# A change to a kernel

A Trainium2 kernel in raw Bass. Each change is traced through the code before it is run; then its result is given, and at the end why.

## The inputs

From the reference program:

~~~python
D_MODEL = 1024
BATCH = 1
SEQ = 256
DEPTH = 2
N_A_LAYERS = DEPTH // 2
N_B_LAYERS = DEPTH - N_A_LAYERS
N_DENSE = (DEPTH + 1) // 2
N_MOE = DEPTH // 2
CONV_K = 31
N_HEADS = 16
HEAD_DIM = D_MODEL // N_HEADS
MOBA_BLOCK = 256
MOBA_TOPK = 3
Q_CHUNK = 32
D_FF = ((8 * D_MODEL // 3 + 255) // 256) * 256
N_EXPERTS = 8
TOP_K_EXPERTS = 2
D_FF_EXPERT = 7 * D_MODEL // 2
ALPHA = (2.0 * DEPTH) ** 0.25
BETA = (8.0 * DEPTH) ** -0.25
LN_EPS = 1e-5
NEG_INF = -1e30
ADA_INIT = 0.5
DEPTH_2 = 1
CHUNK = 64
N_PREV_CHUNKS = 8
BAND = (N_PREV_CHUNKS + 1) * CHUNK
HEAD_DIM_2 = 64
N_HEADS_ATTN = 8
N_HEADS_RWKV = 8
D_ATTN = N_HEADS_ATTN * HEAD_DIM_2
D_RWKV = N_HEADS_RWKV * HEAD_DIM_2
REL_CLIP = 128
DECAY_LORA = 64
AAA_LORA = 64
MV_LORA = 32
GATE_LORA = 160
N_GROUPS = 4
EXPERTS_PER_GROUP = 8
N_EXPERTS_2 = N_GROUPS * EXPERTS_PER_GROUP
TOP_K_IN_GROUP = 2
D_EXPERT = 256
D_PLE = 256
DEEPNORM_ALPHA = (2 * DEPTH_2) ** 0.25
DEEPNORM_BETA = (8 * DEPTH_2) ** -0.25
Q0 = 0
def setup_inputs(seed=0):
    out = dict(first_inputs(seed))
    for name, value in second_inputs(seed + 1).items():
        if name != "x":
            out[name + "_2"] = value
    return out
def setup_inputs(seed=0):
    import zlib
    import numpy as np
    out = dict(_drawn_inputs(seed))
    spreads = {}
    factors = {'ada_b': 3.056,
     'conv_in_b': 4.486,
     'conv_dw_b': 4.397,
     'conv_norm_b': 5.362,
     'conv_out_b': 3.159,
     'kv_ada_b': 4.901,
     'router_b': 2.863,
     'rel_bias_2': 36.92,
     'decay_up_2': 7.658,
     'aaa_base_2': 6.919,
     'k_k_2': 54.183,
     'k_a_2': 8.0,
     'r_k_2': 3.43,
     'gn_g_2': 29.677,
     'gn_b_2': 38.956,
     'router_grp_bias_2': 8.0,
     'router_exp_bias_2': 21.713,
     'w_branch_attn_2': 2.682}
    for name, (base, spread) in spreads.items():
        noise = np.random.default_rng([zlib.crc32(name.encode()), seed]).standard_normal(out[name].shape)
        drawn = base * np.exp(spread * noise) if base else spread * noise
        out[name] = jnp.asarray(drawn.astype(out[name].dtype))
    for name, factor in factors.items():
        out[name] = (out[name] * factor).astype(out[name].dtype)
    return out
~~~

## The kernel

This version passes the check below. Parts that the changes do not touch are left out, as marked.

~~~python
import math
from contextlib import ExitStack
import concourse.bass as bass
from concourse import mybir
F32 = mybir.dt.float32
F32R = mybir.dt.float32r
I32 = mybir.dt.int32
ALU = mybir.AluOpType
ACT = mybir.ActivationFunctionType
AX = mybir.AxisListType.X
P = 128
UNIT = 2048
PE_BLOCKS = 3
SLOTS = 128
RAW, SPLIT = 6, 3
# ... lines 16 to 36 left out
        self.t, self.eng, self.name = tally, eng, name
        self.stage = "start"
        self.last = None
    def tick(self, label=None):
        name = f"{self.name} {self.stage}"
        self.t.count[name] = self.t.count.get(name, 0) + 1
        self.last = (name, self.t.count[name])
        if label:
            self.t.mark(label, *self.last)
        return self.t.sem(name)
    def own(self):
        return self.t.sem(self.last[0]), self.last[1]
# ... lines 49 to 71 left out
def block_pair(nc, A, out, known):
    D, S = 1024, A["x"].shape[1]
# ... lines 74 to 87 left out
    def add(key, w, c0, cols=256, kt=KT, split=True, r0=0):
# ... lines 89 to 181 left out
    with ExitStack() as ctx:
# ... lines 183 to 206 left out
        ident = sb("ident", [P, P])
# ... lines 208 to 221 left out
        before = sb("before", [P, P])
# ... lines 223 to 239 left out
        m_iu = sb("m_iu", [P, P])[:, :]
# ... lines 241 to 263 left out
        def take(pe, job, group="A"):
            i = T.rot.get(group, 0)
            T.rot[group] = i + 1
            b = GROUPS[group][i % len(GROUPS[group])]
            if T.occupant.get(b):
                pe.eng.wait_ge(*T.at("ev " + T.occupant[b]))
            T.occupant[b] = job
            T.banks[job] = b
            return bank[b]
# ... lines 273 to 296 left out
        m_su, m_sl16, m_d16 = (alibi[:, P * i:P * i + P] for i in range(3))
        m_o32, m_o64, m_d64 = prF[:, 1024:1152], prTF[:, 1024:1152], uF[:, 2048:2176]
        four = lambda t: t.rearrange("p (i n) -> p i n", i=4)
        bc4 = lambda m: m.unsqueeze(1).to_broadcast([P, 4, P])
        rt_, kt_, bt_, at_ = tA[:, 0:4, :], tA[:, 4:8, :], tC[:, 4:8, :], tD[:, 0:4, :]
# ... lines 302 to 305 left out
        XA = by_h(flat(tB)[:, 0:1024]), XA2[:, :, :]
        ArbT = by_h(uF[:, 0:1024]), ArbT2[:, :, :]
        ArkT = by_h(uF[:, 1024:2048]), ArkT2[:, :, :]
        ZV = ZV1, ZV2[:, :]
        rF = flat(relb)
        mS = (prF[:, 0:512], prTF[:, 0:512]), (rF[:, 0:512], rF[:, 512:1024])
        mAt = prF[:, 512:1024], rF[:, 1024:1536]
        mSt = prTF[:, 512:1024], rF[:, 1536:2048]
# ... lines 314 to 361 left out
        def attention(pe, name, heads, Q, K, V, between=None):
            mm = nc.tensor.matmul
            bank_o = {}
            for i in range(heads + 3):
                if i < heads:
                    h = i
                    b = take(pe, f"{name} s {h}")
                    k, r = h // 2, slice(64 * (h % 2), 64 * (h % 2) + 64)
                    pe.eng.wait_ge(*T.at(f"{name} qT {k // 2}"))
                    pe.eng.wait_ge(*T.at(f"{name} kT {k // 2}"))
                    mm(b[:, 0:P], Q[r, k, 0:P], K[r, k, 0:P], start=True, stop=True)
                    mm(b[:, P:3 * P], Q[r, k, P:S], K[r, k, :], start=True, stop=True).then_inc(pe.tick(f"mm {name} s {h}"), 1)
                if between:
                    between(i)
                if 2 <= i < heads + 2:
                    h = i - 2
                    b = take(pe, f"{name} pT {h}", "B")
                    pe.eng.wait_ge(*T.at(f"{name} p {h}"))
                    for c in range(3):
                        last = nc.tensor.transpose(b[:, c * P:(c + 1) * P], pr[:, h % 3, c * P:(c + 1) * P],
                                                   ident[:, :])
                    last.then_inc(pe.tick(f"mm {name} pT {h}"), 1)
                if i >= 3:
                    h = i - 3
                    k, r = h // 2, slice(64 * (h % 2), 64 * (h % 2) + 64)
                    if h % 2 == 0:
                        bank_o[k] = take(pe, f"{name} o {k}", "C")
                    b = bank_o[k]
                    pe.eng.wait_ge(*T.at(f"{name} pT {h}"))
                    pe.eng.wait_ge(*T.at(f"{name} v"))
                    hs = slice(64 * h, 64 * h + 64)
                    mm(b[r, 0:S], V[:, 0, hs], prT[:, h % 3, 0:2 * P], start=True, stop=False,
                       skip_group_check=True)
                    mm(b[r, P:S], V[:, 1, hs], prT[:, h % 3, 2 * P:3 * P], start=False, stop=True,
                               skip_group_check=True).then_inc(pe.tick(f"mm {name} o {h}"), 1)
        def rwkv_pe(pe):
            mm = nc.tensor.matmul
            pe.stage = "rwkv"
            def job(name, body, waits=(), group="A"):
                b = take(pe, name, group)
                for label in waits:
                    pe.eng.wait_ge(*T.at(label))
                body(b).then_inc(pe.tick("mm " + name), 1)
            def each(n, one):
                def body(b):
                    for i in range(n):
                        last = one(b, i)
                    return last
                return body
            pe.eng.wait_ge(*T.at("lora landed"))
            for j in range(2):
                blk = lambda w, i: w[:, (2 * j + i) * P:(2 * j + i + 1) * P]
                job(f"zw {j}", each(2, lambda b, i: mm(b[:, i * S:(i + 1) * S], blk(du[0:64, :], i),
                                                           tB[0:64, 7, :], start=True, stop=True)), ["tanh w"])
                job(f"za {j}", each(2, lambda b, i: mm(b[:, i * S:(i + 1) * S], blk(du[64:P, :], i),
                                                           tB[64:P, 4, :], start=True, stop=True)), ["mix 7"])
                def gate(b, i):
                    mm(b[:, i * S:(i + 1) * S], blk(gu1, i), tB[:, 5, :], start=True, stop=False)
                    return mm(b[:, i * S:(i + 1) * S], blk(gu2, i), tB[:, 6, :], start=False, stop=True)
                job(f"gg {j}", each(2, gate), ["sigmoid g"])
            pe.eng.wait_ge(*T.at("chunk masks"))
            for a in range(TT):
                job(f"vtok {a}", each(4, lambda b, i: nc.tensor.transpose(
                    b[:, i * P:(i + 1) * P], tB[:, i, a * P:(a + 1) * P], ident[:, :])), ["mix 7"])
            for name, tile, w in (("ss", lambda k: tC[:, k, :], "k squared"), ("rk", lambda k: tC[:, k, :], "r k")):
                for j in range(2):
                    job(f"{name} {j}", each(2, lambda b, i: mm(b[:, i * S:(i + 1) * S], m_d64,
                                                                   tile(2 * j + i), start=True, stop=True)), [w])
            pe.eng.wait_ge(*T.at("decayed"))
            f4 = lambda t: (lambda i: t[:, i * P:(i + 1) * P])
            def prod(l, rr):
                return each(4, lambda b, i: mm(b[:, i * P:(i + 1) * P], l(i), rr(i), start=True, stop=True))
            def tok(a):
                cs = slice(a * P, (a + 1) * P)
# ... lines 436 to 449 stand in the diff
                job(f"S2 {n} 0", prod(f4(mSt[q]), f4(mS[q][0])), group=f"q{q}")
                job(f"S2t {n} 0", prod(f4(mS[q][0]), f4(mSt[q])), group=f"q{q}")
            def zv(a, q):
                n = f"{a} {q}"
                pe.eng.wait_ge(*T.at(f"Mak {n}"))
                pe.eng.wait_ge(*T.at("Vtok"))
# ... lines 456 to 464 stand in the diff
                power = mS[q][(lev + 1) % 2]
                if lev < 2:
                    job(f"S2 {n} {lev + 1}", prod(f4(mSt[q]), f4(power)), group=f"q{q}")
                if lev < 1:
                    job(f"S2t {n} {lev + 1}", prod(f4(power), f4(mSt[q])), group=f"q{q}")
                pe.eng.wait_ge(*T.at(f"TX {n} {lev}"))
                job(f"XS {n} {lev}", prod(f4(power), lambda i: XA[a][:, 2 * i + q, :]), group=f"q{q}")
            def turn_x(a, q, o):
                n = f"{a} {q}"
                pe.eng.wait_ge(*T.at(f"TX {n} {3 + o}"))
                job(f"TR {n} {o}", each(4, lambda b, i: nc.tensor.transpose(
                    b[:, i * P:(i + 1) * P], XA[a][:, 2 * i + q, :], ident[:, :])), group=f"q{q}")
            def joined(a, q, o):
                n = f"{a} {q}"
                pe.eng.wait_ge(*T.at(f"off {n} {o}"))
                pe.eng.wait_ge(*T.at(f"ev TR {n} {o}"))
                job(f"Q {n} {o}", prod(f4(mSt[q]), f4(mT[q])), group=f"q{q}")
            def joined_x(a, q, o):
                n = f"{a} {q}"
                pe.eng.wait_ge(*T.at(f"ev Q {n} {o}"))
                job(f"XQ {n} {o}", prod(f4(mS[q][0]), lambda i: XA[a][:, 2 * i + q, :]), group=f"q{q}")
            by_chunk = lambda c: (slice(64 * (c % 2), 64 * (c % 2) + 64), slice(64 * c, 64 * c + 64))
            of_head = lambda h: (slice(64 * (h % 2), 64 * (h % 2) + 64), h // 2, slice(64 * h, 64 * h + 64))
            def state_p(c):
                b0, t64 = by_chunk(c)
                pe.eng.wait_ge(*T.at(f"S {c}"))
                b = [take(pe, f"P {c} {q}", f"q{q}") for q in range(2)]
                for h in range(HEADS2):
                    r, i, _ = of_head(h)
                    last = mm(b[h % 2][b0, 64 * i:64 * i + 64], at_[r, i, t64], Sc[r, i, :], start=True, stop=True)
                    if h >= HEADS2 - 2:
                        last.then_inc(pe.tick(f"mm P {c} {h % 2}"), 1)
            def state_u(c):
                b0, _ = by_chunk(c)
                a = c // 2
                if c % 2 == 0:
                    for q in range(2):
                        pe.eng.wait_ge(*T.at(f"TX {a} {q} 5"))
                        pe.eng.wait_ge(*T.at(f"ev ZV {a} {q}"))
                if c:
                    pe.eng.wait_ge(*T.at(f"P {c}"))
                src = Pm if c else ZV[0]
                job(f"U {c}", each(8, lambda b, h: mm(b[b0, 64 * h:64 * h + 64], XA[a][b0, h, b0],
                                                      src[b0, 64 * h:64 * h + 64], start=True, stop=True)), group="state")
            def state_s(c):
                b0, _ = by_chunk(c)
                a = c // 2
                pe.eng.wait_ge(*T.at(f"U {c}"))
                pe.eng.wait_ge(*T.at(f"tok {a}"))
                def body(b, h):
                    r, i, hs = of_head(h)
                    o = b[r, 64 * i:64 * i + 64]
                    mm(o, ktok[b0, hs], Vtok[b0, a, hs], start=True, stop=False, skip_group_check=True)
                    return mm(o, btok[b0, hs], U[b0, hs], start=False, stop=True, skip_group_check=True)
                job(f"S {c}", each(8, body), group="state")
            def out_block(a, h):
                return ps_y[a][64 * (h % 2):64 * (h % 2) + 64, (h // 2) * P:(h // 2 + 1) * P]
            ps_y = {}
            def y_v(a):
                ps_y[a] = take(pe, f"ys {a}", "y")
                for q in range(2):
                    pe.eng.wait_ge(*T.at(f"Ark {a} {q}"))
                for h in range(HEADS2):
                    mm(out_block(a, h), Vtok[:, a, 64 * h:64 * h + 64], ArkT[a][:, h, :], start=h < 2, stop=False,
                       skip_group_check=True)
            def y_s(c):
                _, t64 = by_chunk(c)
                a = c // 2
                pe.eng.wait_ge(*T.at(f"S {c}"))
                for h in range(HEADS2):
                    r, i, _ = of_head(h)
                    o = ps_y[a][r, i * P + 64 * (c % 2):i * P + 64 * (c % 2) + 64]
                    mm(o, Sc[r, i, :], rt_[r, i, t64], start=False, stop=False,
                       skip_group_check=True).then_inc(pe.tick(f"mm ys {c}"), 1)
            def y_u(a):
                for q in range(2):
                    pe.eng.wait_ge(*T.at(f"Arb {a} {q}"))
                pe.eng.wait_ge(*T.at(f"U {2 * a + 1}"))
                for h in range(HEADS2):
                    last = mm(out_block(a, h), U[:, 64 * h:64 * h + 64], ArbT[a][:, h, :], start=False, stop=True,
# ... lines 545 to 558 stand in the diff
            for o in range(2):
# ... lines 560 to 576 stand in the diff
            level(1, 0, 1)
            state_s(1)
            level(1, 1, 1)
            level(1, 0, 2)
            level(1, 1, 2)
            y_v(0)
            y_s(1)
            turn_x(1, 0, 0)
            turn_x(1, 1, 0)
            y_u(0)
            joined(1, 0, 0)
            joined(1, 1, 0)
            tok(1)
            joined_x(1, 0, 0)
            joined_x(1, 1, 0)
            state_p(2)
            turn_x(1, 0, 1)
            turn_x(1, 1, 1)
            y_v(1)
            joined(1, 0, 1)
            joined(1, 1, 1)
            y_s(2)
            joined_x(1, 0, 1)
            joined_x(1, 1, 1)
            state_u(2)
            state_s(2)
            state_p(3)
            y_s(3)
            state_u(3)
            y_u(1)
            for name, tile, w in (("gm", lambda k: yT[:, k, :], "y 1"), ("gv", lambda k: GhF[:, k, :], "y squared")):
                for j in range(2):
                    job(f"{name} {j}", each(2, lambda b, i: mm(b[:, i * S:(i + 1) * S], m_d64,
                                                                   tile(2 * j + i), start=True, stop=True)), [w])
        def rwkv_act(act):
            run = nc.scalar.activation
            act.stage = "rwkv"
            act.eng.wait_ge(*T.at("mix 7"))
            run(tB[0:64, 7, :], tB[0:64, 4, :], ACT.Tanh).then_inc(act.tick("tanh w"), 1)
            run(tB[:, 5:7, :], tB[:, 5:7, :], ACT.Sigmoid).then_inc(act.tick("sigmoid g"), 1)
            for j in range(2):
                act.eng.wait_ge(*T.at(f"mm zw {j}"))
                for i in range(2):
                    run(tC[:, 2 * j + i, :], ps(f"zw {j}")[:, i * S:(i + 1) * S], ACT.Sigmoid,
                                 bias=col("decay_base_2", 2 * j + i)).then_inc(act.tick(f"ev zw {j}"), 1)
                act.eng.wait_ge(*T.at(f"mm za {j}"))
                for i in range(2):
                    run(tC[:, 4 + 2 * j + i, :], ps(f"za {j}")[:, i * S:(i + 1) * S], ACT.Sigmoid,
                                 bias=col("aaa_base_2", 2 * j + i)).then_inc(act.tick(f"ev za {j}"), 1)
                act.eng.wait_ge(*T.at(f"mm gg {j}"))
                run(gg[:, 2 * j:2 * j + 2, :], ps(f"gg {j}")[:, :].rearrange("p (k t) -> p k t", k=2),
                             ACT.Copy).then_inc(act.tick(f"ev gg {j}"), 1)
            T.mark("w a g", *act.last)
            for a in range(TT):
                act.eng.wait_ge(*T.at(f"mm vtok {a}"))
                run(Vtok[:, a, :], ps(f"vtok {a}")[:, :], ACT.Copy).then_inc(act.tick(f"ev vtok {a}"), 1)
            T.mark("Vtok", *act.last)
            act.eng.wait_ge(*T.at("k k_k"))
            act.eng.wait_ge(*T.at("ld done"))
            run(tC[:, 0:4, :], tD[:, 0:4, :], ACT.Square).then_inc(act.tick("k squared"), 1)
            act.eng.wait_ge(*T.at("norm2"))
            run(tC[:, 0:4, :], tC[:, 0:4, :], ACT.Sqrt).then_inc(act.tick("norm"), 1)
            act.eng.wait_ge(*T.at("L done"))
            act.eng.wait_ge(*T.at("mm wa 1.1"))
            run(GhF[:, 0:4, :], four(uF[:, 0:1024]), ACT.Exp).then_inc(act.tick(), 1)
            run(GhF[:, 4:8, :], four(uF[:, 0:1024]), ACT.Exp, scale=-1.0).then_inc(act.tick(), 1)
            run(four(uF[:, 1024:2048]), four(uF[:, 1024:2048]), ACT.Exp).then_inc(act.tick(), 1)
# ... lines 644 to 647 left out
            def tok(a):
                for name, dst in (("ktok", ktok), ("btok", btok)):
# ... lines 650 to 652 left out
                    run(dst, ps(f"{name} {a}")[:, :], ACT.Copy).then_inc(act.tick(f"ev {name} {a}"), 1)
                T.mark(f"tok {a}", *act.last)
            def zv(a, q):
                n = f"{a} {q}"
                act.eng.wait_ge(*T.at(f"mm ZV {n}"))
                dst = ZV[a].rearrange("p (i q v) -> p i q v", i=4, q=2)[:, :, q, :]
                run(dst, ps(f"ZV {n}")[:, 0:256].rearrange("p (i v) -> p i v", i=4), ACT.Copy)\
                    .then_inc(act.tick(f"ev ZV {n}"), 1)
            def square(a, q, lev):
                n = f"{a} {q}"
                act.eng.wait_ge(*T.at(f"mm S2 {n} {lev}"))
                run(mS[q][(lev + 1) % 2], ps(f"S2 {n} {lev}")[:, :], ACT.Copy)\
                    .then_inc(act.tick(f"ev S2 {n} {lev}"), 1)
                if lev < 2:
                    act.eng.wait_ge(*T.at(f"mm S2t {n} {lev}"))
                    run(mSt[q], ps(f"S2t {n} {lev}")[:, :], ACT.Copy).then_inc(act.tick(f"ev S2t {n} {lev}"), 1)
# ... lines 669 to 673 left out
            def joined(a, q, o):
                n = f"{a} {q}"
                act.eng.wait_ge(*T.at(f"mm Q {n} {o}"))
                run(mS[q][0], ps(f"Q {n} {o}")[:, :], ACT.Copy).then_inc(act.tick(f"ev Q {n} {o}"), 1)
            def state_u(c):
                b0 = slice(64 * (c % 2), 64 * (c % 2) + 64)
# ... lines 680 to 684 left out
            def y_out(a):
                act.eng.wait_ge(*T.at(f"mm yu {a}"))
                run(yT[:, :, a * P:(a + 1) * P], four(ps(f"ys {a}")[:, :]), ACT.Copy).then_inc(act.tick(f"ev ys {a}"), 1)
# ... lines 688 to 717 left out
                             ACT.Sqrt, scale=1.0 / 64, bias=eps[:, 1:2]).then_inc(act.tick(f"ev gv {j}"), 1)
            T.mark("y std", *act.last)
            act.eng.wait_ge(*T.at("y out"))
            run(Gh[:, 0:4, :], yT, ACT.Copy).then_inc(act.tick("Gh wb"), 1)
        def rwkv_dve(dve):
            tt, ts, stt = nc.vector.tensor_tensor, nc.vector.tensor_scalar, nc.vector.scalar_tensor_tensor
            dve.stage = "rwkv"
            dve.eng.wait_ge(*T.at("w a g"))
            dve.eng.wait_ge(*T.at("routing constants"))
            for j in range(2):
                s = slice(2 * j, 2 * j + 2)
                ts(tC[:, s, :], tC[:, s, :], -math.exp(-0.5), None, ALU.mult).then_inc(dve.tick(), 1)
            dve.eng.wait_ge(*T.at("mix 7"))
            for k in range(4):
                ts(tD[:, k, :], tA[:, 4 + k, :], col("k_k_2", k), None, ALU.mult).then_inc(dve.tick(), 1)
            T.mark("k k_k", *dve.last)
            dve.eng.wait_ge(*dve.own())
            for k in range(4):
                for c in range(4):
                    cs = slice(64 * c, 64 * c + 64)
                    nc.vector.tensor_tensor_scan(uF[:, 256 * k + 64 * c:256 * k + 64 * c + 64],
                                                          ones[:, 0:64], tC[:, k, cs], 0.0, ALU.mult, ALU.add).then_inc(dve.tick(), 1)
            dve.eng.wait_ge(*dve.own())
            tt(four(uF[:, 1024:2048]), four(uF[:, 0:1024]), tC[:, 0:4, :], ALU.subtract).then_inc(dve.tick("L done"), 1)
            T.mark("ld done", *dve.last)
            for j in range(2):
                dve.eng.wait_ge(*T.at(f"mm ss {j}"))
                ts(tC[:, 2 * j:2 * j + 2, :], ps(f"ss {j}")[:, :].rearrange("p (k t) -> p k t", k=2),
                            1e-24, None, ALU.max).then_inc(dve.tick(f"ev ss {j}"), 1)
            T.mark("norm2", *dve.last)
            dve.eng.wait_ge(*T.at("norm"))
            nc.vector.reciprocal(tC[:, 0:4, :], tC[:, 0:4, :]).then_inc(dve.tick(), 1)
            dve.eng.wait_ge(*dve.own())
            tt(tD[:, 0:4, :], tD[:, 0:4, :], tC[:, 0:4, :], ALU.mult).then_inc(dve.tick(), 1)
            dve.eng.wait_ge(*dve.own())
            for k in range(4):
                ts(tC[:, k, :], tC[:, 4 + k, :], 1.0, col("k_a_2", k), ALU.subtract, ALU.mult).then_inc(dve.tick(), 1)
            dve.eng.wait_ge(*dve.own())
            tt(tC[:, 4:8, :], tC[:, 4:8, :], tD[:, 0:4, :], ALU.mult).then_inc(dve.tick(), 1)
            dve.eng.wait_ge(*dve.own())
            for k in range(4):
                stt(tA[:, 4 + k, :], tC[:, k, :], 1.0, tA[:, 4 + k, :], ALU.add, ALU.mult).then_inc(dve.tick(), 1)
            dve.eng.wait_ge(*dve.own())
            for k in range(4):
                stt(tC[:, k, :], tA[:, 4 + k, :], col("r_k_2", k), tA[:, k, :], ALU.mult, ALU.mult).then_inc(dve.tick(), 1)
            T.mark("r k", *dve.last)
            dve.eng.wait_ge(*dve.own())
            dve.eng.wait_ge(*T.at("exps"))
            tt(rt_, rt_, GhF[:, 0:4, :], ALU.mult).then_inc(dve.tick(), 1)
            tt(kt_, kt_, GhF[:, 4:8, :], ALU.mult).then_inc(dve.tick(), 1)
            tt(bt_, bt_, GhF[:, 4:8, :], ALU.mult).then_inc(dve.tick(), 1)
            stt(at_.rearrange("p k t -> p (k t)"), at_.rearrange("p k t -> p (k t)"), -1.0,
                         uF[:, 1024:2048], ALU.mult, ALU.mult).then_inc(dve.tick(), 1)
            T.mark("decayed", *dve.last)
            for j in range(2):
                s = slice(2 * j, 2 * j + 2)
                dve.eng.wait_ge(*T.at(f"mm rk {j}"))
                dve.eng.wait_ge(*T.at("mm rk 1"))
                tt(tC[:, s, :], tB[:, s, :], ps(f"rk {j}")[:, :].rearrange("p (k t) -> p k t", k=2),
                            ALU.mult).then_inc(dve.tick(f"ev rk {j}"), 1)
            nc.vector.memset(Sc, 0.0).then_inc(dve.tick("S 0"), 1)
            dve.eng.wait_ge(*T.at("chunk masks"))
            dve.eng.wait_ge(*T.at("ev vtok 1"))
            by_head = lambda t, q: t.rearrange("p (i q) t -> p i q t", q=2)[:, :, q, :]
            def masked(a, q, job, dst, mask):
                n = f"{job} {a} {q}"
# ... lines 784 to 800 stand in the diff
                tt(x, x, four(ps(job)[:, :]), ALU.add).then_inc(dve.tick("ev " + job), 1)
                T.mark(f"TX {a} {q} {mark}", *dve.last)
            def off(a, q, o):
                tt(four(mSt[q]), four(mAt[q]), bc4((m_o32, m_o64)[o]), ALU.mult).then_inc(dve.tick(f"off {a} {q} {o}"), 1)
            def state_p(c):
                b0 = slice(64 * (c % 2), 64 * (c % 2) + 64)
                for q in range(2):
                    dve.eng.wait_ge(*T.at(f"mm P {c} {q}"))
                    dve.eng.wait_ge(*T.at(f"ev ZV {c // 2} {q}"))
                    part = lambda t: t.rearrange("p (i q v) -> p i q v", i=4, q=2)[b0, :, q, :]
                    tt(part(Pm), four(ps(f"P {c} {q}")[b0, 0:256]), part(ZV[c // 2]), ALU.add)                        .then_inc(dve.tick(f"ev P {c} {q}"), 1)
                T.mark(f"P {c}", *dve.last)
            def state_s(c):
                dve.eng.wait_ge(*T.at(f"mm S {c}"))
                if c:
                    dve.eng.wait_ge(*T.at(f"mm ys {c}"))
                tt(Sc, Sc, four(ps(f"S {c}")[:, 0:256]), ALU.add).then_inc(dve.tick(f"ev S {c}"), 1)
                dve.eng.wait_ge(*dve.own())
# ... lines 819 to 832 stand in the diff
                for q in range(2):
                    add(a, q, f"XS {a} {q} 2", 3)
                    off(a, q, 0)
                if a:
                    state_s(1)
                for o in range(2):
                    for q in range(2):
                        add(a, q, f"XQ {a} {q} {o}", 4 + o)
                        if o == 0:
                            off(a, q, 1)
                    if a and o == 0:
                        state_p(2)
            state_s(2)
            state_p(3)
            for j in range(2):
                o = yT[:, 2 * j:2 * j + 2, :].rearrange("p k t -> p (k t)")
                dve.eng.wait_ge(*T.at(f"mm gm {j}"))
                dve.eng.wait_ge(*T.at("mm gm 1"))
                stt(o, ps(f"gm {j}")[:, :], -1.0 / 64, o, ALU.mult, ALU.add).then_inc(dve.tick(f"ev gm {j}"), 1)
            T.mark("y centred", *dve.last)
            dve.eng.wait_ge(*T.at("y std"))
            nc.vector.reciprocal(GhF[:, 4:8, :], GhF[:, 4:8, :]).then_inc(dve.tick(), 1)
            dve.eng.wait_ge(*dve.own())
            tt(yT, yT, GhF[:, 4:8, :], ALU.mult).then_inc(dve.tick(), 1)
            dve.eng.wait_ge(*dve.own())
            for k in range(4):
                ts(yT[:, k, :], yT[:, k, :], col("gn_g_2", k), col("gn_b_2", k), ALU.mult, ALU.add).then_inc(dve.tick(), 1)
            dve.eng.wait_ge(*dve.own())
            tt(yT, yT, bonus, ALU.add).then_inc(dve.tick(), 1)
            dve.eng.wait_ge(*dve.own())
            tt(yT, yT, gg, ALU.mult).then_inc(dve.tick("y out"), 1)
            dve.eng.wait_ge(*T.at("Gh wb"))
            tt(Gh[:, 4:8, :], yT, Gh[:, 0:4, :].bitcast(F32), ALU.subtract).then_inc(dve.tick("Gl wb"), 1)
        def bank_view(b):
            return b[:, :].rearrange("p (a c) -> p a c", a=TT)
        gather_order = []
        for k in range(KT):
            gather_order.append((0, "hi", k))
            if k >= 3:
                gather_order.append((0, "lo", k - 3))
        gather_order += [(0, "lo", k) for k in range(KT - 3, KT)]
        gather_order += [(1, part, k) for k in range(KT) for part in ("hi", "lo")]
        gather_bank = lambda i: (i + 4) % 8
        gate_bank, value_bank = (lambda n: n % 2), (lambda n: 2 + n % 2)
        TURN, DOWN, SPARE = 4, 5, 7
        turn_bank = [DOWN, DOWN + 1, SPARE, SPARE]
        def tok_parts(m, j):
            s = (split_before[m.first] + 2) % SPLIT
            both = [ring[:, s, :].rearrange("p (a d) -> p a d", a=TT) for ring in (ring_hi, ring_lo)]
            b = bank_view(ps(f"{m.name} tok {j}"))
            if m.G == 1:
                return [t[:, :, 256 * j:256 * j + 256] for t in both] + [b]
            h, q = 512 * (j // 2), slice(64 * (j % 2), 64 * (j % 2) + 64)
            return [t[:, :, h:h + 512].rearrange("p a (k q) -> p a q k", k=4)[:, :, q, :] for t in both] + \
                [b.rearrange("p a (q k) -> p a q k", k=4)]
        def moe_end_banks(m):
            p = 1 - (m.N - 1) % 2
            return [gate_bank(p), value_bank(p), SPARE, gate_bank(1 - p)]
        def moe_pe(pe, m, H):
            mm, eng, nm = nc.tensor.matmul, pe.eng, m.name
            U, SB = m.first, split_before[m.first]
            tok = [ring[:, (SB + 2) % SPLIT, :].rearrange("p (a d) -> p a d", a=TT) for ring in (ring_hi, ring_lo)]
            n_log = m.E + (m.groups if m.groups > 1 else 0)
            b = take(pe, nm + " logits")
            pe.eng.wait_ge(*T.at(f"{nm} router landed"))
            for a in range(TT):
# ... lines 899 to 903 left out
            for j in range(4):
                b = take(pe, f"{nm} tok {j}")
                for a in range(TT):
                    for k in range(2):
                        last = nc.tensor.transpose(b[:, (2 * a + k) * P:(2 * a + k + 1) * P],
                                                   H[:, 2 * j + k, a * P:(a + 1) * P], ident[:, :])
                last.then_inc(pe.tick(f"mm {nm} tok {j}"), 1)
            b = take(pe, nm + " count", "B")
# ... lines 912 to 963 left out
            def turn(n):
# ... lines 965 to 967 left out
                for k in range(4):
                    last = nc.tensor.transpose(bank[TURN][:, k * P:(k + 1) * P], hid[n % 2][:, k * P:(k + 1) * P],
                                               ident[:, :])
                last.then_inc(pe.tick(f"mm {nm} turn {n}"), 1)
            def down(n):
# ... lines 973 to 979 left out
                for h in range(2):
                    i = m.unit(n, 4 + h)
                    wh, wl = (w.rearrange("p (k n) -> p k n", n=D) for w in halves(i))
                    for c in range(2):
                        o, ns = bank[DOWN + c][:, :], slice(512 * c, 512 * c + 512)
# ... lines 985 to 1001 left out
            def turn_sel(q):
# ... lines 1003 to 1006 left out
                for i in range(2):
                    for a in range(TT):
                        last = nc.tensor.transpose(bank[turn_bank[q]][:, i * S + a * P:i * S + a * P + P],
                                                   psel[:, a, (2 * q + i) * P:(2 * q + i + 1) * P].bitcast(F32),
                                                   ident[:, :])
# ... lines 1012 to 1054 left out
        def moe_act(act, m):
# ... lines 1056 to 1086 left out
            for j in range(4):
                act.eng.wait_ge(*T.at(f"mm {nm} tok {j}"))
                dst, _, src = tok_parts(m, j)
                run(dst, src, ACT.Copy).then_inc(act.tick(f"{nm} tok_hi {j}"), 1)
# ... lines 1091 to 1136 left out
        def moe_dve(dve, m):
# ... lines 1138 to 1161 left out
            def rank(src, n, k, dst):
# ... lines 1163 to 1174 left out
                nc.vector.tensor_reduce(dst, w1.rearrange("p g e j -> p (g e) j"), AX, ALU.add).then_inc(dve.tick(), 1)
# ... lines 1176 to 1222 left out
            for hf in range(2):
                cs = slice(512 * hf, 512 * hf + 512)
                for a in range(TT):
                    ts(psel[:, a, cs], slots[:, cs], rmax[:, a, 7:8], None, ALU.is_equal).then_inc(dve.tick(), 1)
                dve.eng.wait_ge(*dve.own())
                for a in range(TT):
                    stt(psel[:, a, cs], slots[:, cs], rmax[:, a, 0:1], psel[:, a, cs].bitcast(F32),
                        ALU.is_equal, ALU.add).then_inc(dve.tick(), 1)
                T.mark(f"{nm} psel {hf}", *dve.last)
            for j in range(4):
                dve.eng.wait_ge(*T.at(f"{nm} tok_hi {j}"))
                hi_, dst, src = tok_parts(m, j)
                tt(dst, src, hi_.bitcast(F32), ALU.subtract).then_inc(dve.tick(f"ev {nm} tok {j}"), 1)
# ... lines 1236 to 1280 left out
            def hidden(n):
# ... lines 1282 to 1287 left out
                for e in range(512 // w):
                    cs = slice(e * w, (e + 1) * w)
                    i = 0 if m.G == 1 else 2 * (n % 2) + e
                    stt(hid[n % 2][:, cs], gate_act[n % 2][:, cs], ge[:, g, i:i + 1], src[:, cs],
# ... lines 1292 to 1340 left out
        def rest_sp(sp, m, w_gate, w_up, w_down):
            eng, R = sp.eng, lambda what: T.sem(f"{m.name}_rest_{what}")
            per, total = rest_chunks(eng, m)
            with when_full(sp, m):
                with eng.Fori(0, m.E) as e:
                    with eng.Fori(0, per) as c:
                        n = e * per + c
                        eng.wait_ge(R("dve"), n * 7 + 1)
                        for h in range(2):
                            eng.dma_start(rest_w[:, 4 * h:4 * h + 4, :], w_gate(e, slice(512 * h, 512 * h + 512), c))\
                               .then_inc(R("load"), 16)
                        eng.wait_ge(R("pe"), n * 4 + 2)
                        for h in range(2):
                            eng.dma_start(rest_w[:, 4 * h:4 * h + 4, :], w_up(e, slice(512 * h, 512 * h + 512), c))\
# ... lines 1355 to 1358 left out
        def rest_pe(pe, m, H):
            mm, eng, R = nc.tensor.matmul, pe.eng, lambda what: T.sem(f"{m.name}_rest_{what}")
            per, total = rest_chunks(eng, m)
            with when_full(pe, m):
                if H is tD:
                    eng.wait_ge(R("h"), KT)
                with eng.Fori(0, total) as n:
                    eng.wait_ge(R("dve"), n * 7 + 1)
                    for a in range(TT):
                        last = mm(bank[2][:, a * P:(a + 1) * P], rest_col[:, a, :], ident[:, :], start=True, stop=True)
# ... lines 1369 to 1449 left out
        def conv_pool(pool):
            pool.eng.wait_ge(*T.at("ev cols 1"))
            for n, (k, i) in enumerate(pe_taps):
# ... lines 1453 to 1456 left out
                nc.gpsimd.tensor_scalar(diag[k, i], ident[:, :], col("conv_dw_w", k, i), None, ALU.mult)\
# ... lines 1458 to 1468 left out
        def softmax_exp(act, name, heads, dst, between=None):
            run = nc.scalar.activation
            for i in range(heads + 3):
# ... lines 1472 to 1488 left out
                if i >= 3 and (i - 3) % 2 == 1:
                    k = (i - 3) // 2
                    act.eng.wait_ge(*T.at(f"mm {name} o {2 * k + 1}"))
                    run(dst[:, k, :], ps(f"{name} o {k}")[:, 0:S], ACT.Copy).then_inc(act.tick(f"hi {name} o {k}"), 1)
# ... lines 1493 to 1531 left out
        def _(eng):
            sp = Engine(T, eng, "sp")
            def small_load(label, dst, src):
                eng.dma_start(dst, src).then_inc(T.sem(label), 16)
# ... lines 1536 to 1603 left out
            for n, (key, split, kt, c, src) in enumerate(units):
# ... lines 1605 to 1632 left out
                if src is None:
                    for h in range(2):
                        part = moe_src[n][h]
                        dst = ring_raw[:, n % RAW, 1024 * h:1024 * h + 1024]
                        if len(part.shape) == 3:
                            dst = dst.rearrange("p (k n) -> p k n", k=part.shape[1])
                        eng.dma_start(dst, part).then_inc(raw_landed[n % RAW], 16)
                    continue
                dst = view(ring_raw, n % RAW, kt, c)
                half = kt // 2
                for h in range(2):
                    eng.dma_start(dst[:, h * half:(h + 1) * half, :], src[:, h * half:(h + 1) * half, :])\
# ... lines 1645 to 1651 left out
        def _(eng):
# ... lines 1653 to 1655 left out
            eng.memset(ident[:, :], 0.0).then_inc(pool.tick(), 1)
            pool.eng.wait_ge(*pool.own())
            eng.affine_select(out=ident[:, :], in_=ident[:, :], compare_op=ALU.not_equal, fill=1.0,
                                        base=0, pattern=[[-1, P]], channel_multiplier=1).then_inc(pool.tick("ident"), 1)
# ... lines 1660 to 1698 left out
            for m, sign, op, n in ((m_su, 1, ALU.is_gt, 64), (m_sl16, -1, ALU.is_gt, 16), (m_iu, 1, ALU.is_ge, 64)):
# ... lines 1700 to 1704 left out
            eng.memset(m_d16, 1.0).then_inc(pool.tick(), 1)
            keep_blocks(m_d16, 16)
# ... lines 1707 to 1720 left out
            eng.tensor_tensor(m_o32, m_o32, m_d16, ALU.subtract).then_inc(pool.tick("chunk masks"), 1)
        @block.tensor
        def _(eng):
# ... lines 1724 to 1735 left out
            def columns(key, job, Xh, Xl, fresh=None):
# ... lines 1737 to 1739 left out
                banks = [take(pe, i) for i in jobs]
                ready(n)
                wh, wl = weights(n)
                for blk in range(c // P):
                    o = banks[blk // 2][:, (blk % 2) * S:(blk % 2 + 1) * S]
                    for k in range(kt):
# ... lines 1746 to 1748 left out
                        cs = slice(blk * P, (blk + 1) * P)
                        mm(o, wh[:, k, cs], Xh[:, k, :], start=(k == 0), stop=False)
                        mm(o, wh[:, k, cs], Xl[:, k, :], start=False, stop=False)
                        last = mm(o, wl[:, k, cs], Xh[:, k, :], start=False, stop=(k == kt - 1))
# ... lines 1753 to 1755 left out
            def rows_of(key, job, Xh, Xl):
                n = at_unit[key]
                b = take(pe, job)
# ... lines 1759 to 1761 left out
                for t in range(TT):
                    o = b[:, t * c:(t + 1) * c]
                    ts = slice(t * P, (t + 1) * P)
# ... lines 1765 to 1770 left out
            def adaptive(l, j, turned):
                n = at_unit[("ada", l, j)]
                if j % 2 == 0:
                    take(pe, f"ada {l} {j // 2}")
# ... lines 1775 to 1794 left out
            def transposes(job, pairs, group="A"):
                b = take(pe, job, group)
                for o, src in pairs:
                    last = nc.tensor.transpose(b[:, o * P:(o + 1) * P], src, ident[:, :])
                last.then_inc(pe.tick("mm " + job), 1)
            def ln_stats(name, z):
                b = take(pe, "ln " + name)
# ... lines 1802 to 1806 left out
                b = take(pe, "lv " + name)
# ... lines 1808 to 1812 left out
            pe.eng.wait_ge(*T.at("ident"))
# ... lines 1814 to 1824 left out
            b = take(pe, "turn first", "B")
# ... lines 1826 to 1834 left out
            b2 = take(pe, "turn rest", "B")
            rest = lambda l, p: b2[:, 4 * (p - 4):4 * (p - 4) + 4]
            for what, which in conv_order:
# ... lines 1838 to 1841 left out
                if i == 0:
                    dw = take(pe, f"dw {k}", "C")
# ... lines 1844 to 1854 left out
            for j in range(4):
                columns(("conv_out", j), f"out0 {j}", Gh, Gl)
                if j == 0:
                    b3 = take(pe, "turn kv", "B")
# ... lines 1859 to 1866 left out
            acc = [take(pe, f"ffn acc {i}", "D") for i in range(4)]
            late = list(range(8))
            def turned(l, p):
                if p % 2 == 0:
                    take(pe, f"turn {l} {p // 2}")
                return bank[T.banks[f"turn {l} {p // 2}"]][:, 4 * (p % 2):4 * (p % 2) + 4]
            def ffn_down(j):
# ... lines 1874 to 1878 left out
                for cb in range(KT):
                    cs = slice(cb * P, (cb + 1) * P)
                    o = acc[cb // 2][:, (cb % 2) * S:(cb % 2 + 1) * S]
                    for k in range(2):
# ... lines 1883 to 1885 left out
                        mm(o, wh[:, k, cs], Gh[:, g, :], start=first, stop=False, skip_group_check=True)
                        mm(o, wh[:, k, cs], Gl[:, g, :], start=False, stop=False, skip_group_check=True)
                        last = mm(o, wl[:, k, cs], Gh[:, g, :], start=False, stop=end, skip_group_check=True)
# ... lines 1889 to 1973 left out
        def _(eng):
            act = Engine(T, eng, "act")
            run = nc.scalar.activation
            def halves_hi(name, dst, src):
                for j in range(4):
                    act.eng.wait_ge(*T.at(f"f {name} {j}"))
                    run(dst[:, 2 * j:2 * j + 2, :], src[:, 2 * j:2 * j + 2, :], ACT.Copy).then_inc(act.tick(f"hi {name} {j}"), 1)
# ... lines 1981 to 1991 left out
            def affine_hi(name, of, dst):
                for k in range(KT):
                    act.eng.wait_ge(*T.at(f"normed {of} {k // 2}"))
                    g, b = affine_of(name, k)
                    run(dst[:, k, :], tA[:, k, :], ACT.Identity, scale=g, bias=b).then_inc(act.tick(f"hi {name} {k}"), 1)
            def affine_odd(name, of, dst, label):
                for k in range(1, KT, 2):
                    act.eng.wait_ge(*T.at(f"normed {of} {k // 2}"))
                    g, b = affine_of(name, k)
                    run(dst[:, k, :], tA[:, k, :], ACT.Identity, scale=g, bias=b).then_inc(act.tick(f"{label} {k}"), 1)
# ... lines 2002 to 2155 left out
            for key, dst, sc in (("q2", Q2, 0.125), ("k2", K2, 1.0)):
                for j in range(2):
                    split_hi(act, at_unit[(key, j)] + 2)
                    act.eng.wait_ge(*T.at(f"mm {key} {j}"))
                    run(dst[:, 2 * j:2 * j + 2, :],
# ... lines 2161 to 2210 left out
        def _(eng):
            dve = Engine(T, eng, "dve")
            tt, ts, stt = nc.vector.tensor_tensor, nc.vector.tensor_scalar, nc.vector.scalar_tensor_tensor
            def halves_lo(name, dst, src, hi):
                for j in range(4):
                    s = slice(2 * j, 2 * j + 2)
                    dve.eng.wait_ge(*T.at(f"hi {name} {j}"))
                    tt(dst[:, s, :], src[:, s, :], hi[:, s, :].bitcast(F32), ALU.subtract).then_inc(dve.tick(), 1)
            def affine_lo(name, f, dst, hi):
                for j in range(4):
# ... lines 2221 to 2223 left out
                    s = slice(2 * j, 2 * j + 2)
                    dve.eng.wait_ge(*T.at(f"hi {name} {2 * j + 1}"))
                    dve.eng.wait_ge(*dve.own())
                    tt(dst[:, s, :], f[:, s, :], hi[:, s, :].bitcast(F32), ALU.subtract).then_inc(dve.tick(f"lo {name} {j}"), 1)
            def affine_even(name, dst, label):
                for k in range(0, KT, 2):
                    g, b = affine_of(name, k)
                    ts(dst[:, k, :], tA[:, k, :], g, b, ALU.mult, ALU.add).then_inc(dve.tick(f"{label} {k}"), 1)
# ... lines 2232 to 2241 left out
            def modulate(name, l, vs, vb, dst):
                dve.eng.wait_ge(*T.at(f"mods {l} {vs}"))
                dve.eng.wait_ge(*T.at(f"mods {l} {vb}"))
                for k in range(KT):
                    ts(dst[:, k, :], xT[:, k, :], mod(l, vs, k), mod(l, vb, k), ALU.mult, ALU.add).then_inc(dve.tick(), 1)
                    T.mark(f"f {name} {k // 2}", *dve.last)
            def ln(name):
                b = ps("ln " + name)
                dve.eng.wait_ge(*T.at(f"mm mean {name}"))
                for h in range(4):
                    s = slice(2 * h, 2 * h + 2)
# ... lines 2253 to 2258 left out
                for h in range(4):
                    s = slice(2 * h, 2 * h + 2)
# ... lines 2261 to 2474 left out
            for j in range(4):
                dve.eng.wait_ge(*T.at(f"gate p {j}"))
                dve.eng.wait_ge(*T.at(f"mm pp.{j}"))
                s = slice(2 * j, 2 * j + 2)
# ... lines 2479 to 2501 left out
        A = {name: nc.dram_tensor(f"in_{name}", arrays[f"in_{name}"].shape,
                                  _mybir.dt.from_np(arrays[f"in_{name}"].dtype), kind="ExternalInput").ap()
             for name in _INS}
# ... lines 2505 to 2510 left out
~~~

## The check

Each version is built for the chip and then run in the instruction-level simulator with its race detector on. The run must end, and the outputs must be finite and agree with the reference within bounds. A version can fail by a data race, a semaphore race, a deadlock, NaN or inf, wrong values, a read of memory that it has not written, or a refusal by the build. The simulator fills memory that was never written with NaN and refuses most reads of bytes that still belong to an earlier tile.

## Change 1, to the kernel above

~~~diff
--- before.py
+++ after.py
@@ -436,14 +436,19 @@
                 for q, (name, src) in enumerate((("ktok", kt_), ("btok", bt_))):
                     job(f"{name} {a}", each(4, lambda b, i: nc.tensor.transpose(
                         b[:, i * P:(i + 1) * P], src[:, i, cs], ident[:, :])), group=f"q{q}")
-            def outer(a, q, name, l, rr):
-                r, cs = slice(64 * q, 64 * q + 64), slice(a * P, (a + 1) * P)
-                job(f"{name} {a} {q}", each(4, lambda b, i: mm(b[:, i * P:(i + 1) * P], l[r, i, cs], rr[r, i, cs],
-                                                               start=True, stop=True)), group=f"q{q}")
-            def strict(a, q):
-                outer(a, q, "At", bt_, at_)
-                outer(a, q, "A", at_, bt_)
-                outer(a, q, "Mak", kt_, at_)
+            def outer(a, name, l, rr):
+                cs = slice(a * P, (a + 1) * P)
+                b = [take(pe, f"{name} {a} {q}", f"q{q}") for q in range(2)]
+                for i in range(4):
+                    for q in range(2):
+                        r = slice(64 * q, 64 * q + 64)
+                        last = mm(b[q][:, i * P:(i + 1) * P], l[r, i, cs], rr[r, i, cs], start=True, stop=True)
+                        if i == 3:
+                            last.then_inc(pe.tick(f"mm {name} {a} {q}"), 1)
+            def strict(a):
+                outer(a, "At", bt_, at_)
+                outer(a, "A", at_, bt_)
+                outer(a, "Mak", kt_, at_)
             def squares(a, q):
                 n = f"{a} {q}"
                 pe.eng.wait_ge(*T.at(f"TX {n} 0"))
@@ -456,9 +461,9 @@
                 job(f"ZV {n}", each(4, lambda b, i: mm(
                     b[:, i * 64:i * 64 + 64], mS[q][1][:, i * P:(i + 1) * P],
                     Vtok[:, a, 128 * i + 64 * q:128 * i + 64 * q + 64], start=True, stop=True)), group=f"q{q}")
-            def reads(a, q):
-                outer(a, q, "Arb", bt_, rt_)
-                outer(a, q, "Ark", kt_, rt_)
+            def reads(a):
+                outer(a, "Arb", bt_, rt_)
+                outer(a, "Ark", kt_, rt_)
             def level(a, q, lev):
                 n = f"{a} {q}"
                 pe.eng.wait_ge(*T.at(f"S2 {n} {lev}"))
@@ -545,14 +550,12 @@
                               skip_group_check=True)
                 last.then_inc(pe.tick(f"mm yu {a}"), 1)
             tok(0)
-            strict(0, 0)
-            strict(0, 1)
+            strict(0)
             squares(0, 0)
             zv(0, 0)
             squares(0, 1)
             zv(0, 1)
-            reads(0, 0)
-            reads(0, 1)
+            reads(0)
             for lev in range(3):
                 level(0, 0, lev)
                 level(0, 1, lev)
@@ -560,17 +563,15 @@
                 for step in (turn_x, joined, joined_x):
                     step(0, 0, o)
                     step(0, 1, o)
-            strict(1, 0)
+            strict(1)
             state_u(0)
-            strict(1, 1)
             squares(1, 0)
             zv(1, 0)
             state_s(0)
             squares(1, 1)
             zv(1, 1)
-            reads(1, 0)
+            reads(1)
             state_p(1)
-            reads(1, 1)
             level(1, 0, 0)
             state_u(1)
             level(1, 1, 0)
@@ -784,17 +785,20 @@
                 dve.eng.wait_ge(*T.at("mm " + n))
                 tt(dst, four(ps(n)[:, :]), bc4(mask), ALU.mult).then_inc(dve.tick("ev " + n), 1)
                 T.mark(n, *dve.last)
-            def strict(a, q):
-                masked(a, q, "At", four(mAt[q]), m_su)
-                dve.eng.wait_ge(*dve.own())
-                tt(four(mSt[q]), four(mAt[q]), bc4(m_d16), ALU.mult).then_inc(dve.tick(), 1)
-                masked(a, q, "A", four(mS[q][0]), m_sl16)
-                dve.eng.wait_ge(*dve.own())
-                tt(by_head(XA[a], q), four(mSt[q]), bc4(ident[:, :]), ALU.add).then_inc(dve.tick(f"TX {a} {q} 0"), 1)
-                masked(a, q, "Mak", four(mS[q][1]), m_su)
-            def reads(a, q):
-                masked(a, q, "Arb", by_head(ArbT[a], q), m_iu)
-                masked(a, q, "Ark", by_head(ArkT[a], q), m_iu)
+            def strict(a):
+                for q in range(2):
+                    masked(a, q, "At", four(mAt[q]), m_su)
+                    dve.eng.wait_ge(*dve.own())
+                    tt(four(mSt[q]), four(mAt[q]), bc4(m_d16), ALU.mult).then_inc(dve.tick(), 1)
+                for q in range(2):
+                    masked(a, q, "A", four(mS[q][0]), m_sl16)
+                    tt(by_head(XA[a], q), four(mSt[q]), bc4(ident[:, :]), ALU.add).then_inc(dve.tick(f"TX {a} {q} 0"), 1)
+                for q in range(2):
+                    masked(a, q, "Mak", four(mS[q][1]), m_su)
+            def reads(a):
+                for name, dst in (("Arb", ArbT[a]), ("Ark", ArkT[a])):
+                    for q in range(2):
+                        masked(a, q, name, by_head(dst, q), m_iu)
             def add(a, q, job, mark):
                 x = by_head(XA[a], q)
                 dve.eng.wait_ge(*T.at("mm " + job))
@@ -819,14 +823,12 @@
                 tt(Sc, Sc, eLC[:, :, c].unsqueeze(2).to_broadcast([P, 4, 64]),
                             ALU.mult).then_inc(dve.tick(f"S {c + 1}"), 1)
             for a in range(TT):
-                strict(a, 0)
-                strict(a, 1)
+                strict(a)
                 if a:
                     state_s(0)
-                reads(a, 0)
+                reads(a)
                 if a:
                     state_p(1)
-                reads(a, 1)
                 for lev in range(2):
                     add(a, 0, f"XS {a} 0 {lev}", lev + 1)
                     add(a, 1, f"XS {a} 1 {lev}", lev + 1)
~~~

### Trace

1. Hunks in order.
 - PE `outer`/`strict`: one call now serves both q. Two banks are taken, from groups q0 and q1, and matmuls alternate between rows 0:64 and 64:128. The increments are `mm {name} {a} 0` and `mm {name} {a} 1`, at i == 3.
 - PE `reads`: both q in one call, for Arb and then Ark.
 - PE start sequence: `strict(0)` and `reads(0)` replace pairs of calls.
 - PE a = 1 sequence: all of `strict(1)` precedes `state_u(0)`, and all of `reads(1)` precedes `state_p(1)`.
 - DVE `strict`/`reads`: reordered by job, then q. Buffers are mAt[q], mSt[q], mS[q][0], mS[q][1], XA[a], ArbT[a], ArkT[a]. One `dve.eng.wait_ge(*dve.own())`, between the A mask and the XA add, is gone.
 - DVE main loop: `strict(a)` and `reads(a)`. `state_p(1)` now follows both q of reads.

2. PE `outer`, trips by hand. For At, a = 0: i = 0, q = 0 writes b[0] columns 0:128 from rows 0:64; i = 0, q = 1 writes b[1] columns 0:128 from rows 64:128. At i = 2 the columns are 256:384. At i = 3 (columns 384:512) each q's last matmul carries its increment. Each bank receives 512 fp32, exactly one bank. Could two row tiles meet in one bank? The destinations come from different `take` groups, f"q{q}", and the passing code keeps jobs of q0 and q1 outstanding together. The Trainium skill's PSUM page forbids different row tiles in the same bank at once. The `GROUPS` table is left out, but the two group names hold separate occupants, and nothing printed joins them. `start=True` on every block: nothing accumulates in these banks, so clearing has_written bits harms nothing.

3. Does `mm At 0 0` cover all four blocks of q = 0? Its increment is on the i = 3, q = 0 matmul. The Trainium skill's TensorE page says matmuls start and complete in program order, so the earlier three q = 0 matmuls are done. Closed by `if i == 3: last.then_inc(...)`.

4. Bank reuse within `strict`. `take` for A waits on `ev` of the bank's previous occupant. If a group has one bank, A of q = 0 waits for `ev At a 0` and A of q = 1 for `ev At a 1`. DVE does both At masks before any A mask, so these arrive. Mak then needs `ev A a 0` and `ev A a 1`; DVE performs both A masks before Mak. No cycle.

5. The a = 1 order. PE: strict(1), state_u(0), squares(1,0), zv(1,0), state_s(0), squares(1,1), zv(1,1), reads(1), state_p(1). DVE: strict(1), state_s(0), reads(1), state_p(1).
 - The takes of strict(1) follow `XQ 0 q 1`, whose ev comes from DVE's a = 0 trip, earlier in its queue.
 - squares(1,0) waits `TX 1 0 0`, signalled in DVE strict(1), which needs only PE strict(1), already issued.
 - DVE state_s(0) waits `mm S 0`. PE issues it before reads(1), and it needs U 0 and `tok 0` from ACT.
 - P 1 1 now takes a q1 bank after Arb and Ark 1 1. DVE evacuates Ark 1 1 before `state_p(1)`.
 The printed orders agree on PE and DVE. ACT's calling order is left out; its waits are by label.

6. Write-after-read over a. strict(1) rewrites mSt[q], mS[q][0], mS[q][1] and mAt[q]. PE's last a = 0 readers are joined (`Q 0 q 1`, reading mSt) and joined_x (`XQ 0 q 1`, reading mS[q][0]). Both are issued before strict(1)'s matmuls, and DVE waits on `mm At 1 q` before writing. PE completes in order, so PE's own reads close.

7. The removed wait in DVE `strict`. `tt(by_head(XA[a], q), four(mSt[q]), bc4(ident[:, :]), ALU.add)` reads mSt[q], which `tt(four(mSt[q]), four(mAt[q]), bc4(m_d16), ALU.mult).then_inc(dve.tick(), 1)` writes on the same engine. Number the DVE increments from k within strict:
 - k+1: mask At q0 (mAt[0]); then a wait for k+1.
 - k+2: mSt[0].
 - k+3: mask At q1 (mAt[1]); then a wait for k+3.
 - k+4: mSt[1].
 - k+5: mask A q0; k+6: XA q0, reads mSt[0].
 - k+7: mask A q1; k+8: XA q1, reads mSt[1].

8. Is k+6 ordered after k+2? The wait for k+3 lies between them on the one counter `dve rwkv`. A count of k+3 includes the increment of k+2. So q = 0 closes by the second `dve.own()` of the first loop.

9. Is k+8 ordered after k+4? The DVE waits between are only those inside `masked`: `mm A a 0` and `mm A a 1`. Neither is an own wait. Could one of them imply k+4 through PE? PE issues A of q = 1 after `take(pe, "A a 1", "q1")`, which waits at most for the ev of the bank's last occupant. With one bank that is `ev At a 1`, which is k+3. With more banks it is something older. Since `strict` issues only At before A, no PE wait on the path names k+4 or a later DVE count. In the first trip, `pe.eng.wait_ge(*T.at("decayed"))` is older still. So nothing requires increment k+4 before k+8 reads mSt[1]. The former code waited `dve.own()` after the A mask, which covered exactly this.

10. Does queue order alone suffice? The Trainium skill's VectorE page states that the DRAIN does not make a same-engine read-after-write safe, and that a semaphore is needed between writer and reader in the compiler's view. It also records that one intervening DVE op removed the staleness measured on silicon. Here three ops intervene, so on a chip the values might well be right. That is an observed effect, not an ordering; a race detector that follows semaphores has no edge. The printed passing code puts an own wait, or a round trip through another engine, between dependent DVE operations: `tt(Sc, ...)` followed by `dve.eng.wait_ge(*dve.own())`, and the chain of `yT` updates. The unordered pair is therefore mSt[1] written at k+4 and read at k+8, first at a = 0.

11. Other DVE places. `reads`: Arb q0, q1 and Ark q0, q1 write disjoint head slices of ArbT[a] and ArkT[a], each gated by `mm`, with no DVE reader. Mak writes mS[q][1], with no DVE reader. PE's squares reads mSt[1] after `TX a 1 0`, which is counted at k+8 and thus covers k+4. These close.

12. Weighing. Bank use, counts, and the wait order of PE and DVE hold. The one fault found is in DVE `strict`: the add into XA for q = 1 reads mSt[1] with no wait on the op that wrote it, on every schedule and already in the first strict(0). The forecast is a data race in SBUF. The remaining doubt is whether the detector treats three intervening ops on one engine as ordering.

Verdict before the run: it fails with a data race (chance of passing: 14 in 100).

### Result

The version failed with a data race.

~~~text
RaceCondition: Single-core race (core 0)
READ(relb_57) without proper synchronization with prior op WRITE(relb_57) which is DVE instruction #1269, but this READ is only synchronized with DVE instructions through #1268.
Prior Instruction I-23453 : DVE TensorTensor wait:S[dve_rwkv]>=50 out=[dt.float32@relb_57_set+1536:[[2048, 128], [1, 512]]] in=[dt.float32@relb_57_set+1024:[[2048, 128], [1, 512]], dt.float32@alibi_set+256:[[384, 128], [0, 4], [1, 128]]] op=AluOpType.mult  update:S[dve_rwkv]++1
Current Instruction I-23459 : DVE TensorTensor out=[dt.float32@tB_set+128:[[2048, 128], [256, 4], [1, 128]]] in=[dt.float32@relb_57_set+1536:[[2048, 128], [1, 512]], dt.float32@ident_set:[[128, 128], [0, 4], [1, 128]]] op=AluOpType.add  update:S[dve_rwkv]++1
~~~

## Trying a fix

Step 9 found this fault. Its increments k+4 and k+8 are the message's DVE instruction #1269, writing mSt[1] (relb_57, offset 1536), and the XA add for q = 1. That read is synchronized only through #1268; a repair must supply a DVE wait covering k+4 or an explicit drain between the two.

~~~diff
--- before.py
+++ after.py
@@ -793,4 +793,5 @@
                 for q in range(2):
                     masked(a, q, "A", four(mS[q][0]), m_sl16)
+                    dve.eng.wait_ge(*dve.own())
                     tt(by_head(XA[a], q), four(mSt[q]), bc4(ident[:, :]), ALU.add).then_inc(dve.tick(f"TX {a} {q} 0"), 1)
                 for q in range(2):
~~~

The wait restored after each A mask names that mask's increment, k+5 for q = 0 and k+7 for q = 1. Both counts include the mSt writes at k+2 and k+4, so both adds are ordered. It names an already issued DVE instruction, so it adds no deadlock and changes no count. The remaining risk is a second race in the regrouped order that this one hid, for instance in the left-out ACT order. Chance of passing: 91 in 100.

The patched version passed the check.

The pass confirms that the restored own wait closes the race, though the patched version was not run on a chip. It is a real ordering, but more than needed. The q = 0 add was already covered, and the q = 1 add now also waits for both A masks, which it does not read. The wait before the q = 0 add names k+5 and so already counts k+4. By the same count, one own wait between the first two loops, naming k+4, would order both adds. The change's regrouping stays; only its removal of the wait is taken back. No other printed place needs mending.

## Why change 1 failed

The deciding rule is the check's: a read needs a semaphore path to the write, on one engine too (there an explicit drain between them also serves). The former `strict` had it in the own wait after each A mask. The Trainium skill's VectorE page agrees that the DRAIN gives none, but records that one intervening DVE op removed the measured staleness. Here three intervene, so harm on a chip is unlikely (not run).

The trace in hindsight. The forecast was right. Steps 7 to 9 decided it, and they hold. The doubt left in step 12, whether the detector lets three intervening operations on one engine stand for an order, is settled: it does not. Steps 2 and 4 rested on the left-out `GROUPS` table and step 5 on ACT's left-out calling order; the pass of the patched version shows no fault there under the check.

To carry over. When a loop over one index is split into phases and an own-engine wait is dropped, count the engine's increments for each index: an earlier iteration may be covered by the next one's wait, while the last iteration's write is covered only if a wait after that write, and before its read, counts it, directly or through another engine, or an explicit drain stands between them.
